# A change to a kernel

A Trainium2 kernel in raw Bass. Each change is traced through the code before it is run; then its result is given, and at the end why.

## The inputs

From the reference program:

~~~python
D_MODEL = 1024
BATCH = 1
SEQ = 1024
DEPTH = 2
DEC_BATCH = 8
DEC_SEQ = 4
PAST_LEN = 4096
PAGE_SIZE = 128
N_MIXERS = 2
HEAD_DIM = 64
A_HEADS = 12
A_KV_HEADS = 4
A_GROUP = A_HEADS // A_KV_HEADS
WINDOW = 128
BLOCK = 128
W_BUF = min(WINDOW, PAST_LEN)
B_WIDTH = 768
B_GROUPS = 4
B_GROUP_DIM = B_WIDTH // B_GROUPS
CHUNK = 128
X_HEADS = 4
X_WIDTH = X_HEADS * HEAD_DIM
N_MEM = 256
D_FF = 2816
CONV_W = 3
N_A = (DEPTH + 1) // 2
N_B = DEPTH // 2
A_Q = A_HEADS * HEAD_DIM
A_KV = A_KV_HEADS * HEAD_DIM
A_IN = A_Q + 2 * A_KV + X_WIDTH
A_OUT = A_Q + X_WIDTH
B_IN = 2 * B_WIDTH + X_WIDTH
B_OUT = B_WIDTH + X_WIDTH
EPS = 1e-6
NEG = -1e30
kernel_name = 'swa_sink_gmlp_chunk_memattn_convffn_step'
~~~

The reference program's inputs, by name, type and shape:

~~~text
x_prompt: float32 [1, 1024, 1024]
x_sample: float32 [8, 4, 1024]
cache_win_k: float32 [1, 8, 128, 4, 64]
cache_win_v: float32 [1, 8, 128, 4, 64]
cache_mem_k: float32 [2, 8, 256, 4, 64]
cache_mem_v: float32 [2, 8, 256, 4, 64]
state_conv: float32 [2, 8, 2, 2816]
mem_prompt: float32 [1, 256, 1024]
norm1_g: float32 [2, 1024]
norm2_g: float32 [2, 1024]
mem_norm_g: float32 [2, 1024]
w_in_a: float32 [1, 1024, 1536]
q_norm_a: float32 [1, 64]
k_norm_a: float32 [1, 64]
sinks_a: float32 [1, 12]
w_out_a: float32 [1, 1024, 1024]
w_in_b: float32 [1, 1024, 1792]
v_norm_b: float32 [1, 768]
w_s_b: float32 [1, 4, 128, 128]
b_s_b: float32 [1, 4, 128]
w_out_b: float32 [1, 1024, 1024]
w_mem_kv: float32 [2, 1024, 512]
xq_norm: float32 [2, 64]
xk_norm: float32 [2, 64]
w_ffn_in: float32 [2, 1024, 5632]
conv_w: float32 [2, 3, 2816]
conv_b: float32 [2, 2816]
w_down: float32 [2, 2816, 1024]
~~~

## The kernel

This version passes the check below. Parts that the changes do not touch are left out, as marked.

~~~python
from contextlib import ExitStack
import concourse.bass as bass
from concourse import mybir
F32 = mybir.dt.float32
F32R = mybir.dt.float32r
ACT = mybir.ActivationFunctionType
ALU = mybir.AluOpType
AX = mybir.AxisListType.X
P = 128
D_MODEL = 1024
KD = D_MODEL // P
SEQ = 1024
DEC_BATCH = 8
DEC_SEQ = 4
TS = DEC_BATCH * DEC_SEQ
T = TS + SEQ
NCH = 3
CH = T // NCH
BLOCK = 128
NB = SEQ // BLOCK
HD = 64
A_KV = 4
N_MEM = 256
D_FF = 2816
NF = D_FF // P
NG = NF // 2
EPS = 1e-6
# ... lines 28 to 34 stand in the diff
R_OUTB = R_INB + IN_B
R_FFN[1] = R_OUTB + OUT_U
S_INA = N_MEMU
S_OUTA = S_INA + IN_A
S_FFN = [S_OUTA + OUT_U, 0]
S_INB = S_FFN[0] + FFN_UNITS
S_OUTB = S_INB + IN_B
S_FFN[1] = S_OUTB + OUT_U
N_STREAM = S_FFN[1] + FFN_UNITS
SEL_ALL = 10
# ... lines 45 to 51 stand in the diff
    return list(range(IN_A)) if layer == 0 else [12, 13, *range(6, 12), *range(6)]
def stat_tiles(layer):
# ... lines 54 to 57 left out
    return [(q // NCH, q % NCH, 1 + q % 5, q - 4 if q >= 5 else None) for q in range(30)]
def spread_b(q):
# ... lines 60 to 69 stand in the diff
        out += [("swa", q, 2 * b) for q in range(6) for b in range(NB // 2)]
    return out
def item(layer, n):
    kind, q, b = item_pairs(layer)[n // 2]
# ... lines 74 to 85 left out
CUT_ORDER = ([6, 7, 0, 1, 2, 3, 4, 5], [0, 1, 2, 3, 4, 5, 6, 7])
# ... lines 87 to 92 left out
def hybrid_step(nc, d, o, slopes):
    ctx = ExitStack()
    with ctx:
        cursor = [(nc.sbuf_base + 31) // 32 * 32]
        def size(shape):
            n = 4
            for s in shape[1:]:
                n *= s
            return (n + 31) // 32 * 32
        def put(name, shape, dt=F32):
            t = nc.alloc_sbuf_tensor_at(name, shape, dt, offset=cursor[0])
            cursor[0] += size(shape)
            return t
        def sem(name):
            return ctx.enter_context(nc.semaphore(name))
        x = put("x", [P, KD, T])
        raw = put("raw", [P, 2, D_MODEL])
        w_hi = put("w_hi", [P, 2, D_MODEL], F32R)
        w_lo = put("w_lo", [P, 2, D_MODEL], F32R)
        ident = put("ident", [P, P])
        sel = put("sel", [P, NSEL, 32])
        gain = put("gain", [P, 6, KD])
        hgain = put("hgain", [P, 6])
        qgain = put("qgain", [P, 3])
        vgain = put("vgain", [P, 6])
        cols = put("cols", [P, 8])
        sink_p = put("sink_p", [P, 12])
        sink_s = put("sink_s", [P, 3])
# ... lines 121 to 128 stand in the diff
        h_hi = put("h_hi", [P, KD, T], F32R)
        h_lo = put("h_lo", [P, KD, T], F32R)
        r_at = cursor[0]
        cursor[0] = h_at
# ... lines 133 to 137 left out
        s_p = put("s_p", [P, 4, N_MEM])
# ... lines 139 to 170 stand in the diff
        bias = put("bias", [P, 2, 2, 256])
        stat = put("stat", [P, 4, 3, 2])
# ... lines 173 to 176 left out
        cursor[0] = r_at + 10 * size([P, T])
        p_t = put("p_t", [P, 2, 2 * 2 * P])
        cursor[0] = keep_at
# ... lines 180 to 185 left out
        cursor[0] = gate_at
        vn_tok = put("vn_tok", [P, 2, 768])
        mixed = put("mixed", [P, 2, 6 * P])
        cursor[0] = gate_at
# ... lines 190 to 192 left out
        cursor[0] = end_b
# ... lines 194 to 196 left out
        cursor[0] = r_at
# ... lines 198 to 204 left out
        assert cursor[0] <= keep_at - size([P, NSEL, P])
        top = nc.sbuf_usable_end // 32 * 32
        cursor[0] = top - (2 * size([P, T]) + size([P, 4, CH]) + 2 * size([P, CH]))
# ... lines 208 to 213 stand in the diff
        rb = put("rb", [P, T])
        assert mix_at + size([P, 2, T]) <= rb_at and gate_at + size([P, 2, T]) <= rb_at
        assert end_a <= top and end_b <= top, (end_a, end_b, top)
        ps = ctx.enter_context(nc.psum_tensor("ps", [P, 8, 512], F32))
        def banks(b, n, width):
# ... lines 219 to 225 stand in the diff
        hi_cut = sem("hi_cut")
        prepped = sem("units_prepared")
# ... lines 228 to 233 stand in the diff
        recip = sem("rstd_written")
        spread = sem("rstd_spread")
        rb_taken = sem("rstd_of_tokens_written")
        h_cut = sem("h_high_parts")
        h_ready = sem("h_low_parts")
        outs = sem("outputs_written")
        state_stored = sem("conv_state_written")
# ... lines 241 to 253 stand in the diff
        for l in range(2):
            names = ("z_sq", "z_stat", "z_root", "z_rstd", "z_spread", "z_normed", "turned", "turned_taken",
# ... lines 256 to 260 left out
            mx.append({n: sem(f"{n}{l}") for n in names if l == 1 or n not in gate_names})
        a_pre, c0_done, conv1, conv_done, silued, c_scaled, g_cut, g_done = (
            [sem(f"{n}{l}") for l in range(2)] for n in
            ("prefix_copied", "conv_started", "conv_tap1", "conv_done", "silu_done", "silu_scaled", "g_high",
             "g_ready"))
# ... lines 266 to 287 stand in the diff
                sp.dma_start(s_k[:, i, :, 0:BLOCK], d["s_k"][:, i]).then_inc(m["caches"], 16)
            sp.dma_start(s_mk[0][:, :, :, :], d["s_mk"][0]).then_inc(m["caches"], 16)
            sp.wait_ge(freed[0], 3 * ((R_INA + IN_A) // 2))
            sp.wait_ge(freed[1], 3 * ((R_INA + IN_A) // 2))
            sp.dma_start(o["win_v_p"], z[:, 10:12, T - BLOCK:T]).then_inc(v_stored, 16)
# ... lines 293 to 307 left out
        def _(pool):
            def low(slot, n, hi, lo):
                pool.wait_ge(hi_cut, n + 1)
                pool.tensor_tensor(lo, raw[:, slot], hi.bitcast(F32), ALU.subtract).then_inc(prepped, 1)
            def low_up(n, slot_n, slot_r):
                low(slot_n, n, w_hi[:, slot_r], w_lo[:, slot_r])
            def low_down(n, slot_n, q):
                low(slot_n, n, d_hi[:, q], d_lo[:, q])
# ... lines 316 to 324 stand in the diff
                with pool.Fori(0, pairs) as i:
# ... lines 326 to 352 left out
            for l in range(2):
# ... lines 354 to 371 left out
                def sample_step(step):
# ... lines 373 to 378 left out
                    if step == "memory norm":
                        pool.wait_ge(m["s_recip"], 3 if l == 0 else 1)
                        v = s_p[:, 3, :]
                        pool.tensor_scalar(v, v, ss[:, 5, 3:4], 1.0, ALU.mult, ALU.mult).then_inc(m["s_normed"], 1)
                if l == 0:
                    pool.wait_ge(m["z_normed"], 30)
                    make_bias(0)
                    make_bias(1)
                pool.memset(sp_pad[:, :, :], 0.0).then_inc(m["ppad_zeroed"], 1)
                for it, (kind, q, b) in enumerate(item_pairs(l)):
# ... lines 389 to 411 left out
        def _(pe):
            def products(out, hi_w, lo_w, hi_x, lo_x, ks, first=True, last=True, landed=None):
                ins = None
                for n, k in enumerate(ks):
                    if landed is not None:
                        landed(k)
                    a, b = hi_w(k), lo_w(k)
                    pe.matmul(out, a, hi_x(k), start=(first and n == 0), stop=False)
# ... lines 420 to 445 stand in the diff
                mm.then_inc(ssq_sum, 1)
            def norm_spread(w, c):
                pe.wait_ge(recip, w + 1)
                if c == 2:
                    pe.wait_ge(rb_taken, NCH * w + 1)
                pe.matmul(ps[:, 6 + c % 2, 0:CH], sel_t[32 * c:32 * c + 32, SEL_ALL, :], rstd[32 * c:32 * c + 32, :],
                          start=True, stop=True).then_inc(spread, 1)
            def first_units(w, n, r, early=None):
                unit(n, r, 0, w=w)
                norm_stat(w)
                def after(c):
                    if c == 1:
                        norm_spread(w, 0)
                        norm_spread(w, 1)
# ... lines 460 to 484 stand in the diff
                    for t in range(4):
                        mm = pe.matmul(ps[0:32, 7, 0:N_MEM], sel[:, t, :], mk_sq[:, t, :], start=(t == 0),
                                       stop=(t == 3))
                    mm.then_inc(mem_st, 1)
                if u in (3, 4):
                    pe.wait_ge(mem_rs, 2)
                    if u == 4:
                        pe.wait_ge(mem_kn, 2)
                    for t in range(2 * (u - 3), 2 * (u - 3) + 2):
                        pe.matmul(ps[:, 7, (t % 2) * N_MEM:(t % 2 + 1) * N_MEM], sel_t[0:32, t, :], mem_rstd[:, :],
                                  start=True, stop=True).then_inc(mem_bc, 1)
                if u in (5, 6):
                    l = u - 5
                    if u == 5:
                        pe.wait_ge(mem_kn, 4)
                    else:
                        pe.wait_ge(mem_vd, 1)
                    for kc in range(2):
                        for t in range(2):
                            mm = pe.transpose(ps[:, 7, (kc * 2 + t) * P:(kc * 2 + t + 1) * P],
                                              mv_t[:, 2 * l + t, kc * P:(kc + 1) * P], ident[:, :])
                    mm.then_inc(mem_vt, 1)
            def mixer_stats(l, tiles, m, t):
                idx = tiles.index(t)
                pe.wait_ge(m["z_sq"], idx + 1)
                zs = z_sq if l == 0 else z_sq1
                for c in range(NCH):
                    mm = pe.matmul(ps[32 * c:32 * c + 32, 6, 0:CH], sel[:, sel_of(l, t), :],
                                   zs[:, idx % 2, c * CH:(c + 1) * CH], start=(idx == 0),
                                   stop=(idx == len(tiles) - 1), skip_group_check=True)
                mm.then_inc(m["z_stat"], 1)
# ... lines 516 to 699 left out
            for l in range(2):
# ... lines 701 to 724 stand in the diff
                            pe.wait_ge(m["turned_taken"], q - 1)
                        bank = 7 if q % 2 == 0 else 0
                        for b in ([2 * q, 2 * q + 1] if q < 4 else [8]):
                            w, t0 = (BLOCK, TS + b * BLOCK) if b < 8 else (TS, 0)
# ... lines 729 to 796 left out
        @block.scalar
# ... lines 798 to 810 stand in the diff
                    act.wait_ge(*free)
                if turn is not None:
                    act.wait_ge(consts, 16 * NCONST)
                scopy(dst, raw[:, slot]).then_inc(hi_cut, 1)
            def high_up(n, r):
                high_of_unit(n, n % 2, w_hi[:, r % 2], (proj, 3 * (r - 1)) if r >= 2 else None)
            def square(w, e):
                oo, c = e // NCH, e % NCH
                src = x[:, oo, c * CH:(c + 1) * CH]
                if oo == 0:
                    if w >= 1:
                        act.wait_ge(ssq_sum, w)
# ... lines 823 to 883 stand in the diff
                    act.activation(mem_root_t[:, :], ps[0:32, 7, 0:N_MEM], ACT.Sqrt, bias=cols[0:32, 0:1],
                                   scale=1.0 / HD).then_inc(mem_root, 1)
                if u in (5, 6):
                    l = u - 5
                    act.wait_ge(mem_vt, l + 1)
                    scopy(mem_v[:, l, :, :], ps[:, 7, :].rearrange("p (k f) -> p k f", k=2)).then_inc(mem_vd, 1)
                if u == 6:
                    act.wait_ge(mem_kn, 4)
                    act.dma_start(o["mem_k"], mem_k[:, :, :]).then_inc(outs, 16)
                    n_out[0] += 1
# ... lines 894 to 1044 left out
            for l in range(2):
                m = mx[l]
# ... lines 1047 to 1060 stand in the diff
                        act.activation(z[:, t, :], z[:, t, :], ACT.Gelu).then_inc(m["gelud"], 1)
                    if t in tiles:
                        if l == 1 and t < 12:
                            act.wait_ge(m["gelud"], u - 1)
                        if u >= 2:
# ... lines 1066 to 1072 stand in the diff
                                       scale=cols[0:96, 1 + l:2 + l]).then_inc(m["z_root"], 1)
                if l == 0:
                    for q in range(5):
                        act.wait_ge(m["turned"], q + 1)
                        bank = 7 if q % 2 == 0 else 0
# ... lines 1078 to 1131 left out
            for oo in range(KD):
                act.wait_ge(dn_added, 24 * (2 * NG - 1) + 3 * (oo + 1))
                act.dma_start(o["y"][:, oo], x[:, oo]).then_inc(outs, 16)
# ... lines 1135 to 1152 stand in the diff
                STT(out=h_lo[:, k, cs], in0=x[:, k, cs], scalar=gain[:, g_i, k:k + 1], in1=h_hi[:, k, cs].bitcast(F32),
                    op0=ALU.mult, op1=ALU.subtract).then_inc(h_ready, 1)
# ... lines 1155 to 1189 stand in the diff
                    dve.reciprocal(mem_rstd[:, :], mem_root_t[:, :]).then_inc(mem_rs, 1)
# ... lines 1191 to 1197 stand in the diff
                m = mx[l]
# ... lines 1199 to 1437 left out
            for l in range(2):
                m = mx[l]
# ... lines 1440 to 1456 stand in the diff
                            dve.wait_ge(m["z_spread"], q + 1)
                            for t in for_tiles:
                                zz = z[:, t, cs]
                                g_c = vgain[:, t - 6:t - 5] if t < 12 else qgain[:, 2:3]
                                STT(out=zz, in0=zz, scalar=g_c, in1=ps[:, bank, 0:CH], op0=ALU.mult,
                                    op1=ALU.mult).then_inc(m["z_normed"], 1)
# ... lines 1463 to 1471 stand in the diff
                        t, c = q // NCH, q % NCH
                        g_c = qgain[:, 0:1] if t < 6 else hgain[:, 1:2] if t < 8 else qgain[:, 1:2]
                        dve.wait_ge(m["z_spread"], q + 1)
# ... lines 1475 to 1532 left out
    stream = []
# ... lines 1534 to 1552 left out
    tiles = lambda v: v.reshape(-1, P).T
    twice = lambda v: np.concatenate([v, v])
    gain = np.stack([tiles(a[n][l]) for n in ("norm1_g", "norm2_g", "mem_norm_g") for l in range(2)], 1)
    hgain = np.stack([twice(v) for v in (a["q_norm_a"][0], a["k_norm_a"][0], a["xq_norm"][0], a["xq_norm"][1],
                                         a["xk_norm"][0], a["xk_norm"][1])], 1)
# ... lines 1558 to 1561 left out
    cols = np.zeros((P, 8), f4)
# ... lines 1563 to 1568 left out
    sel = np.zeros((P, NSEL, 32), f4)
# ... lines 1570 to 1573 left out
    sel_t = np.tile(sel.transpose(2, 1, 0), (3, 1, 1))
# ... lines 1575 to 1583 left out
    ws = a["w_s_b"][0]
# ... lines 1585 to 1595 left out
        "vgain": tiles(a["v_norm_b"][0]), "cols": cols,
# ... lines 1597 to 1627 left out
    mem = lambda v: np.stack([rows(v[:, 2 * l:2 * l + 2]) for l in range(2)]).reshape(2, 1, N_MEM, 4, HD)
    state = g["state"].transpose(0, 3, 2, 1).reshape(2, 18, D_FF)
    outs = (
        y[TS:].reshape(1, SEQ, D_MODEL), y[:TS].reshape(DEC_BATCH, DEC_SEQ, D_MODEL),
        win(rows(g["win_k_p"])), win(rows(g["win_v_p"])),
        rows(g["chunk_p"]).reshape(1, 1, BLOCK, 768),
        mem(g["mem_k"]), mem(g["mem_v"]),
        state[:, 16:].reshape(2, 1, 2, D_FF),
# ... lines 1636 to 1640 left out
~~~

## The check

Each version is built for the chip and then run in the instruction-level simulator with its race detector on. The run must end, and the outputs must be finite and agree with the reference within bounds. A version can fail by a data race, a semaphore race, a deadlock, NaN or inf, wrong values, a read of memory that it has not written, or a refusal by the build. The simulator fills memory that was never written with NaN and refuses most reads of bytes that still belong to an earlier tile. The race detector takes semaphore waits and drains, with what follows from them, as order. Queue order serves between TensorE's matmuls and transposes, except in the row-tile case below; on another engine it does not order a compute instruction's write after an earlier compute instruction's read, whatever the distance. It also counts as data races, when nothing orders them, two engines on one PSUM bank and 32-partition quadrant, reads included; two matmuls from different row tiles of one tiling mode into one bank and quadrant; and two Pool instructions in which different Q7 cores both read or both write the same 16 partitions, the cores being counted from each operand's start partition. A wait on an engine's compute instruction covers its earlier compute instructions. Most reads of SBUF or PSUM bytes last written under another tensor's name are refused, padding included.

## Change 1, to the kernel above

~~~diff
--- before.py
+++ after.py
@@ -28,7 +28,7 @@
 N_MEMU = 8
 IN_A, IN_B, OUT_U = 12, 14, 8
 FFN_UNITS = 3 * NF
-R_INA = N_MEMU
+R_INA = 0
 R_OUTA = R_INA + IN_A
 R_FFN = [R_OUTA + OUT_U, 0]
 R_INB = R_FFN[0] + 2 * NF
@@ -45,7 +45,6 @@
 ALL_ROW = 20
 NSEL = 11
 N_SSQ = (KD - 1) * NCH
-X_PIECES = [0, 0, 3, 6, 9, 12, 16, 20, 24]
 RING = 4
 KEYS_S = BLOCK + TS
 def unit_tiles(layer):
@@ -60,10 +59,14 @@
     parts = [6 * (i + 1) if i < NCH else 18 + i - NCH + 1 for i in range(9)]
     s_i, for_tiles = (SEL_ALL, list(range(6, 12))) if q < NCH else (q // NCH - 1, [11 + q // NCH])
     return s_i, q % NCH, 6 + q % 2, parts[q - 2] if q >= 2 else None, for_tiles
-def piece(w, e):
-    return (e % NCH, e // NCH) if w == 0 else (e // KD, e % KD)
-def piece_index(w, c, k):
-    return NCH * k + c if w == 0 else KD * c + k
+def piece(e):
+    return e // KD, e % KD
+FRONT = [("in", 0), ("in", 1)]
+for _u in range(2, IN_A):
+    FRONT.append(("in", _u))
+    if _u < 6:
+        FRONT += [("mem", 2 * (_u - 2)), ("mem", 2 * (_u - 2) + 1)]
+FRONT_X = [(0, 0), (1, 0), (0, 1), (1, 1), (0, 2), (1, 2)]
 def item_pairs(layer):
     out = [("mem", p, 2 * b) for p in range(2) for b in range(NB // 2)]
     if layer == 0:
@@ -121,8 +124,16 @@
         nsink_p = put("nsink_p", [P, 12])
         nsink_s = put("nsink_s", [P, 3])
         conv_c = put("conv_c", [P, 2, NF, 4])
+        state_at = cursor[0]
         state_in = put("state_in", [P, NF, 16])
+        state_out_at = cursor[0]
         state_out = put("state_out", [P, NF, 18])
+        state_end = cursor[0]
+        cursor[0] = state_at
+        mem_root_t = put("mem_root_t", [32, N_MEM])
+        cursor[0] = state_out_at
+        mem_rstd = put("mem_rstd", [32, N_MEM])
+        cursor[0] = state_end
         mem_k = put("mem_k", [P, 4, N_MEM])
         mem_v = put("mem_v", [P, 2, 2, 256])
         h_at = cursor[0]
@@ -139,32 +150,35 @@
         sp_pad = put("sp_pad", [P, 5, 256])
         assert cursor[0] <= r_at
         cursor[0] = r_at
-        mem_x = put("mem_x", [P, KD, N_MEM])
-        hm_hi = [put(f"hm_hi{l}", [P, KD, N_MEM], F32R) for l in range(2)]
-        hm_lo = [put(f"hm_lo{l}", [P, KD, N_MEM], F32R) for l in range(2)]
-        Z_OVER_MEM = (cursor[0] - r_at) // size([P, T])
-        mem_ssq = put("mem_ssq", [P, N_MEM])
-        mem_root_t = put("mem_root_t", [32, N_MEM])
-        mem_rstd = put("mem_rstd", [32, N_MEM])
-        mem_rb = put("mem_rb", [P, N_MEM])
-        mk_raw = put("mk_raw", [P, 4, N_MEM])
-        mk_sq = put("mk_sq", [P, 4, N_MEM])
-        mv_t = put("mv_t", [P, 4, N_MEM])
-        mem_end = cursor[0]
-        cursor[0] = r_at
         z = put("z", [P, IN_B, T])
         assert cursor[0] <= r_at + 50688 + 9216
         cursor[0] = r_at + size([P, IN_A, T])
+        v_tok_at = cursor[0]
         v_tok = put("v_tok", [P, NB + 1, 256])
-        assert mem_end <= cursor[0]
         sel_t = put("sel_t", [3 * 32, NSEL, P])
         keep_at = cursor[0]
         nd_p = put("nd_p", [P, 2 * BLOCK])
         nd_s = put("nd_s", [P, KEYS_S])
         mix_at = cursor[0]
         z_sq = put("z_sq", [P, 2, T])
-        cursor[0] = mix_at
-        mem_sq = put("mem_sq", [P, KD, N_MEM])
+        hole_at = cursor[0]
+        mv_t = put("mv_t", [P, 4, N_MEM])
+        mem_rb = put("mem_rb", [P, N_MEM])
+        hole_end = cursor[0]
+        cursor[0] = v_tok_at
+        mem_x = put("mem_x", [P, KD, N_MEM])
+        cursor[0] = r_at
+        x_sq = put("x_sq", [P, KD, T])
+        cursor[0] = r_at + 8 * size([P, T])
+        hm_hi = put("hm_hi", [P, KD, N_MEM], F32R)
+        hm_lo = put("hm_lo", [P, KD, N_MEM], F32R)
+        assert cursor[0] <= r_at + IN_A * size([P, T])
+        cursor[0] = r_at + 6 * size([P, T])
+        mem_sq = put("mem_sq", [P, 2, N_MEM])
+        mem_ssq = put("mem_ssq", [P, N_MEM])
+        assert cursor[0] <= r_at + 7 * size([P, T])
+        cursor[0] = r_at + 7 * size([P, T])
+        mk_sq = put("mk_sq", [P, 4, N_MEM])
         cursor[0] = mix_at
         s_exp = put("s_exp", [P, RING, 2, 258])
         s_raw = put("s_raw", [P, 2, 2, 258])
@@ -208,6 +222,7 @@
         assert cursor[0] >= mix_at, (cursor[0], mix_at)
         ssq = put("ssq", [P, T])
         sq_ring = put("sq_ring", [P, 4, CH])
+        assert hole_at >= mix_at + size([P, 2, T]) and hole_end <= cursor[0]
         root = put("root", [96, CH])
         rstd = put("rstd", [96, CH])
         rb_at = cursor[0]
@@ -219,7 +234,8 @@
             return ps[:, b:b + n, :].rearrange("p b n -> p (b n)")[:, 0:width]
         consts = sem("consts_landed")
         consts2 = sem("sel_t_landed")
-        x_landed = [sem(f"x_landed{j}") for j in range(4)]
+        gain_landed = sem("gain_landed")
+        x_landed = [sem(f"x_landed{j}") for j in range(NCH)]
         mem_landed = sem("mem_landed")
         state_landed = sem("state_landed")
         raw_landed = [sem(f"raw_landed{s}") for s in range(2)]
@@ -228,6 +244,7 @@
         proj = sem("chunks_projected")
         freed = [sem(f"chunks_taken{s}") for s in range(2)]
         squared = sem("squares_written")
+        squared_x = sem("x_squares_written")
         ssq_added = sem("squares_added")
         ssq_sum = sem("square_sums")
         rooted = sem("roots_written")
@@ -241,13 +258,14 @@
         neg = sem("constants_derived")
         v_stored = sem("window_v_stored")
         n_out = [0]
-        mem_sqd, mem_sum, mem_st, mem_root, mem_rs, mem_bc = (sem(f"mem_{n}") for n in
-            ("squared", "summed", "stat", "root", "rstd", "spread"))
+        mem_sqd, mem_add, mem_st, mem_root, mem_rs, mem_bc = (sem(f"mem_{n}") for n in
+            ("squared", "squares_added", "stat", "root", "rstd", "spread"))
         mem_hc, mem_hr = (sem(f"mem_h_{n}") for n in ("high", "ready"))
         mem_rbt, mem_stored = sem("mem_rstd_of_tokens_written"), sem("mem_v_stored")
         mem_kn, mem_vt = sem("mem_k_normed"), sem("mem_v_turned")
         mem_vd = sem("mem_v_taken")
         mem_ksq = sem("mem_k_squared")
+        mem_proj, mem_taken = sem("mem_projected"), sem("mem_projections_taken")
         mx = []
         gate_names = ("gate_in", "masked", "gate_turned", "gate_taken", "gate_mixed", "gate_biased", "gate_mult",
                       "gelud")
@@ -266,22 +284,24 @@
         dn_done, dn_added = sem("down_projected"), sem("down_added")
         zeroed = sem("conv_padding_zeroed")
         st_copied = sem("conv_state_copied")
-        CONST_LOADS = [("ident", ident), ("sel", sel), ("gain", gain), ("hgain", hgain), ("vgain", vgain),
+        CONST_LOADS = [("ident", ident), ("sel", sel), ("hgain", hgain), ("vgain", vgain),
                        ("cols", cols), ("sink_p", sink_p), ("sink_s", sink_s), ("conv_c", conv_c),
                        ("nd_p", nd_p), ("nd_s", nd_s)]
         NCONST = len(CONST_LOADS)
         block = ctx.enter_context(nc.Block())
         @block.sync
         def _(sp):
-            for s in range(2):
-                sp.dma_start(raw[:, s], d["w"][s]).then_inc(raw_landed[s], 16)
+            for n, (kind, q) in enumerate(FRONT):
+                if n >= 2:
+                    sp.wait_ge(prepped, n - 1)
+                sp.dma_start(raw[:, n % 2], d["w"][S_INA + q if kind == "in" else q]).then_inc(raw_landed[n % 2], 16)
             def stream(i0, i1):
                 with sp.Fori(i0, i1) as i:
                     for s in range(2):
                         sp.wait_ge(prepped, 2 * i + s - 1)
                         sp.dma_start(raw[:, s:s + 1], d["w"][bass.ds(2 * i + s, 1)].rearrange("o p n -> p o n")) \
                           .then_inc(raw_landed[s], 16)
-            stream(1, (S_OUTA + 2) // 2)
+            stream(S_OUTA // 2, (S_OUTA + 2) // 2)
             m = mx[0]
             sp.wait_ge(proj, 3 * (R_INA + IN_A))
             for i in range(2):
@@ -316,9 +336,9 @@
             def add_squares(w, parts):
                 for p in parts:
                     c = p % NCH
-                    pool.wait_ge(squared, (N_SSQ + NCH) * w + NCH + p + 1)
+                    pool.wait_ge(squared, (N_SSQ + NCH) * (w - 1) + NCH + p + 1)
                     if p >= NCH:
-                        pool.wait_ge(ssq_added, N_SSQ * w + p - 2)
+                        pool.wait_ge(ssq_added, N_SSQ * (w - 1) + p - 2)
                     ch = ssq[:, c * CH:(c + 1) * CH]
                     pool.tensor_tensor(ch, ch, sq_ring[:, p % 4], ALU.add).then_inc(ssq_added, 1)
             def low_pairs(n0, pairs):
@@ -420,26 +440,28 @@
                     pe.matmul(out, a, lo_x(k), start=False, stop=False)
                     ins = pe.matmul(out, b, hi_x(k), start=False, stop=(last and n == len(ks) - 1))
                 return ins
-            def unit(n, r, slot, w=None, early=None, after=None, cut=None):
+            def chunk(slot, ws, c, ks, landed):
+                t0 = c * CH
+                products(ps[:, 3 * slot + c, 0:CH],
+                         lambda k: w_hi[:, ws, k * P:(k + 1) * P], lambda k: w_lo[:, ws, k * P:(k + 1) * P],
+                         lambda k: h_hi[:, k, t0:t0 + CH], lambda k: h_lo[:, k, t0:t0 + CH], ks, landed=landed) \
+                    .then_inc(proj, 1)
+            def unit(n, r, slot, w=None, early=None, after=None, cut=None, ws=None):
                 pe.wait_ge(prepped, n + 1)
                 for c in range(NCH):
                     pe.wait_ge(freed[slot], 3 * r + c - 2)
                     if early is not None:
                         early(c)
-                    t0 = c * CH
-                    landed = None if w is None else \
-                        (lambda k: pe.wait_ge(h_ready, KD * NCH * w + piece_index(w, c, k) + 1))
-                    products(ps[:, 3 * slot + c, 0:CH],
-                             lambda k: w_hi[:, slot, k * P:(k + 1) * P], lambda k: w_lo[:, slot, k * P:(k + 1) * P],
-                             lambda k: h_hi[:, k, t0:t0 + CH], lambda k: h_lo[:, k, t0:t0 + CH],
-                             range(KD) if cut is None else CUT_ORDER[cut],
-                             landed=landed if cut is None else
-                             (lambda k: pe.wait_ge(mx[cut]["o_done"], KD * c + CUT_ORDER[cut].index(k) + 1))) \
-                        .then_inc(proj, 1)
+                    if cut is not None:
+                        chunk(slot, slot, c, CUT_ORDER[cut],
+                              lambda k: pe.wait_ge(mx[cut]["o_done"], KD * c + CUT_ORDER[cut].index(k) + 1))
+                    else:
+                        chunk(slot, slot if ws is None else ws, c, range(KD), None if w is None else
+                              (lambda k: pe.wait_ge(h_ready, KD * NCH * w + KD * c + k + 1)))
                     if after is not None:
                         after(c)
             def norm_stat(w):
-                pe.wait_ge(ssq_added, N_SSQ * (w + 1))
+                pe.wait_ge(ssq_added, N_SSQ * w)
                 for c in range(NCH):
                     mm = pe.matmul(ps[32 * c:32 * c + 32, 7, 0:CH], sel[:, SEL_ALL, :], ssq[:, c * CH:(c + 1) * CH],
                                    start=True, stop=True)
@@ -460,25 +482,45 @@
                     if c == 2:
                         norm_spread(w, 2)
                 unit(n + 1, r, 1, early=early, after=after)
-            pe.wait_ge(consts, 16 * NCONST)
-            for r in range(N_MEMU):
-                l, s = r // 4, r % 2
-                pe.wait_ge(prepped, r + 1)
-                if r >= 2:
-                    pe.wait_ge(freed[s], 3 * (r // 2))
+            def x_squares(ks):
+                for k in ks:
+                    pe.wait_ge(squared_x, NCH * (k + 1))
+                    for c in range(NCH):
+                        mm = pe.matmul(ps[32 * c:32 * c + 32, 7, 0:CH], sel[:, SEL_ALL, :],
+                                       x_sq[:, k, c * CH:(c + 1) * CH], start=(k == 0), stop=(k == KD - 1),
+                                       skip_group_check=True)
+                if ks[-1] == KD - 1:
+                    mm.then_inc(ssq_sum, 1)
+            def mem_unit(n, r, u):
+                l, bank = r // 4, 3 * ((u + 1) % 2) + r % 2
+                pe.wait_ge(prepped, n + 1)
+                if r % 2 == 0:
+                    pe.wait_ge(freed[(u + 1) % 2], 3 * ((u + 1) // 2))
                 landed = (lambda k: pe.wait_ge(mem_hr, KD * l + k + 1)) if r % 4 == 0 else None
-                products(ps[:, 3 * s, 0:N_MEM], lambda k: w_hi[:, s, k * P:(k + 1) * P],
-                         lambda k: w_lo[:, s, k * P:(k + 1) * P], lambda k: hm_hi[l][:, k, :],
-                         lambda k: hm_lo[l][:, k, :], range(KD), landed=landed).then_inc(proj, 3)
-                if r == 0:
-                    pe.wait_ge(mem_sum, 1)
-                    pe.matmul(ps[0:32, 6, 0:N_MEM], sel[:, SEL_ALL, :], mem_ssq[:, :], start=True, stop=True) \
-                        .then_inc(mem_st, 1)
-                if r == 1:
-                    pe.wait_ge(mem_rs, 1)
-                    pe.wait_ge(consts2, 16)
-                    pe.matmul(ps[:, 7, 0:N_MEM], sel_t[0:32, SEL_ALL, :], mem_rstd[:, :], start=True, stop=True) \
-                        .then_inc(mem_bc, 1)
+                products(ps[:, bank, 0:N_MEM], lambda k: w_hi[:, n % 2, k * P:(k + 1) * P],
+                         lambda k: w_lo[:, n % 2, k * P:(k + 1) * P], lambda k: hm_hi[:, k, :],
+                         lambda k: hm_lo[:, k, :], range(KD), landed=landed).then_inc(mem_proj, 1)
+            def mem_stat():
+                pe.wait_ge(rb_taken, 3)
+                pe.wait_ge(mem_add, KD - 1)
+                pe.matmul(ps[0:32, 7, 0:N_MEM], sel[:, SEL_ALL, :], mem_ssq[:, :], start=True, stop=True) \
+                    .then_inc(mem_st, 1)
+            def mem_spread():
+                pe.wait_ge(mem_rs, 1)
+                pe.matmul(ps[:, 7, 0:N_MEM], sel_t[0:32, SEL_ALL, :], mem_rstd[:, :], start=True, stop=True) \
+                    .then_inc(mem_bc, 1)
+            def front():
+                for q, (u, c) in enumerate(FRONT_X):
+                    pe.wait_ge(prepped, u + 1)
+                    chunk(u, u, c, range(KD), lambda k: pe.wait_ge(h_ready, KD * c + k + 1))
+                    if q == 3:
+                        pe.wait_ge(consts, 16 * NCONST)
+                        x_squares(range(0, 4))
+                    if q == 4:
+                        x_squares(range(4, 8))
+                pe.wait_ge(consts2, 16)
+                for c in range(NCH):
+                    norm_spread(0, c)
             def memory_step(u):
                 if u == 2:
                     pe.wait_ge(mem_ksq, 4)
@@ -701,24 +743,42 @@
                 m = mx[l]
                 s0, r0, nu = (S_INA, R_INA, IN_A) if l == 0 else (S_INB, R_INB, IN_B)
                 tiles = stat_tiles(l)
-                first_units(2 * l, s0, r0 // 2)
-                for u in range(2, nu):
-                    def after(c):
-                        q = NCH * (u - (IN_B - 3)) + c
-                        s_i, _, bank, need, _ = spread_b(q)
-                        pe.wait_ge(m["z_rstd"], 1)
-                        if need is not None:
-                            pe.wait_ge(m["z_normed"], need)
-                        pe.matmul(ps[:, bank, 0:CH], sel_t[32 * c:32 * c + 32, s_i, :], rstd[32 * c:32 * c + 32, :],
-                                  start=True, stop=True).then_inc(m["z_spread"], 1)
-                    unit(s0 + u, (r0 + u) // 2, u % 2, after=after if l == 1 and u >= IN_B - 3 else None)
-                    if u - 2 < len(tiles):
-                        mixer_stats(l, tiles, m, tiles[u - 2])
-                    if l == 0:
-                        memory_step(u)
+                if l == 0:
+                    front()
+                    for n, (kind, q) in enumerate(FRONT):
+                        if n >= 2 and kind == "in":
+                            def after(c):
+                                if q == 2 and c == 0:
+                                    mem_stat()
+                                if q == 2 and c == 2:
+                                    mem_spread()
+                            def early(c):
+                                if 3 <= q <= 6 and c < 2:
+                                    pe.wait_ge(mem_taken, 2 * (q - 3) + c + 1)
+                            unit(n, q // 2, q % 2, early=early, after=after, ws=n % 2)
+                            if q - 2 < len(tiles):
+                                mixer_stats(l, tiles, m, tiles[q - 2])
+                            memory_step(q - 4)
+                        elif n >= 2:
+                            mem_unit(n, q, 2 + q // 2)
+                else:
+                    first_units(2 * l, s0, r0 // 2)
+                    for u in range(2, nu):
+                        def after(c):
+                            q = NCH * (u - (IN_B - 3)) + c
+                            s_i, _, bank, need, _ = spread_b(q)
+                            pe.wait_ge(m["z_rstd"], 1)
+                            if need is not None:
+                                pe.wait_ge(m["z_normed"], need)
+                            pe.matmul(ps[:, bank, 0:CH], sel_t[32 * c:32 * c + 32, s_i, :],
+                                      rstd[32 * c:32 * c + 32, :], start=True, stop=True).then_inc(m["z_spread"], 1)
+                        unit(s0 + u, (r0 + u) // 2, u % 2, after=after if u >= IN_B - 3 else None)
+                        if u - 2 < len(tiles):
+                            mixer_stats(l, tiles, m, tiles[u - 2])
                 if l == 0:
                     for q in range(5):
                         if q == 0:
+                            pe.wait_ge(mem_vd, 2)
                             pe.wait_ge(freed[0], 3 * ((R_INA + IN_A) // 2))
                             pe.wait_ge(freed[1], 3 * ((R_INA + IN_A) // 2))
                         if q >= 2:
@@ -798,13 +858,14 @@
         def _(act):
             def scopy(out, in_):
                 return act.activation(out, in_, ACT.Copy)
-            act.dma_start(mem_x[:, :, :], d["mem_t"]).then_inc(mem_landed, 16)
+            act.dma_start(gain[:, :, :], d["gain"]).then_inc(gain_landed, 16)
+            for c in range(NCH):
+                act.dma_start(x[:, :, c * CH:(c + 1) * CH], d["x_t"][:, :, c * CH:(c + 1) * CH]) \
+                    .then_inc(x_landed[c], 16)
             for name, t in CONST_LOADS:
                 act.dma_start(t[:], d[name]).then_inc(consts, 16)
+            act.dma_start(mem_x[:, :, :], d["mem_t"]).then_inc(mem_landed, 16)
             act.dma_start(sel_t[:, :, :], d["sel_t"]).then_inc(consts2, 16)
-            def load_x(j):
-                act.dma_start(x[:, 2 * j:2 * j + 2, :], d["x_t"][:, 2 * j:2 * j + 2, :]).then_inc(x_landed[j], 16)
-            load_x(0)
             def high_of_unit(n, slot, dst, free=None, turn=None):
                 act.wait_ge(raw_landed[slot], 16 * (n // 2 + 1 if turn is None else turn))
                 if free is not None:
@@ -823,61 +884,74 @@
                     act.activation(ssq[:, c * CH:(c + 1) * CH], src, ACT.Square).then_inc(squared, 1)
                 else:
                     p = e - NCH
-                    if N_SSQ * w + p >= 4:
-                        need = N_SSQ * w + p - 3 if p >= 4 else N_SSQ * w
+                    if N_SSQ * (w - 1) + p >= 4:
+                        need = N_SSQ * (w - 1) + p - 3 if p >= 4 else N_SSQ * (w - 1)
                         act.wait_ge(ssq_added, need)
                     act.activation(sq_ring[:, p % 4], src, ACT.Square).then_inc(squared, 1)
-            def norm_root(w, n, r):
+            def norm_root(w, n=None, r=None):
                 act.wait_ge(ssq_sum, w + 1)
                 act.wait_ge(outs, 16 * n_out[0])
                 act.activation(root[:, :], ps[0:96, 7, 0:CH], ACT.Sqrt, bias=cols[0:96, 0:1],
                                scale=1.0 / D_MODEL).then_inc(rooted, 1)
-                high_up(n, r)
+                if n is not None:
+                    high_up(n, r)
                 for c in range(NCH):
                     act.wait_ge(spread, NCH * w + c + 1)
                     scopy(rb[:, c * CH:(c + 1) * CH], ps[:, 6 + c % 2, 0:CH]).then_inc(rb_taken, 1)
             def high_of_h(w, e):
-                c, k = piece(w, e)
+                c, k = piece(e)
                 g_i = (0, 2, 1, 3)[w]
                 cs = slice(c * CH, (c + 1) * CH)
                 act.activation(h_hi[:, k, cs], x[:, k, cs], ACT.Copy, scale=gain[:, g_i, k:k + 1]) \
                     .then_inc(h_cut, 1)
-            for n in range(2):
-                high_up(n, n)
-            load_x(1)
-            act.wait_ge(mem_landed, 16)
+            def high_front(n):
+                free = None
+                if n >= 2:
+                    kind, q = FRONT[n - 2]
+                    free = (proj, 5 if q == 0 else 3 * (q + 1)) if kind == "in" else (mem_proj, q + 1)
+                high_of_unit(n, n % 2, w_hi[:, n % 2], free)
+            def high_of_mem(l):
+                act.wait_ge(mem_landed, 16)
+                if l == 1:
+                    act.wait_ge(mem_proj, 4)
+                for k in range(KD):
+                    act.activation(hm_hi[:, k, :], mem_x[:, k, :], ACT.Copy, scale=gain[:, 4 + l, k:k + 1]) \
+                        .then_inc(mem_hc, 1)
+            high_front(0)
+            high_front(1)
+            act.wait_ge(gain_landed, 16)
+            for e in range(KD * NCH):
+                if e % KD == 0:
+                    act.wait_ge(x_landed[e // KD], 16)
+                high_of_h(0, e)
+            for k in range(KD):
+                for c in range(NCH):
+                    cs = slice(c * CH, (c + 1) * CH)
+                    act.activation(x_sq[:, k, cs], x[:, k, cs], ACT.Square).then_inc(squared_x, 1)
+            high_front(2)
+            act.wait_ge(ssq_sum, 1)
+            high_of_mem(0)
             act.wait_ge(consts, 16 * NCONST)
-            for l in range(2):
-                for k in range(KD):
-                    act.activation(hm_hi[l][:, k, :], mem_x[:, k, :], ACT.Copy, scale=gain[:, 4 + l, k:k + 1]) \
-                        .then_inc(mem_hc, 1)
-                if l == 0:
-                    act.activation(mem_sq[:, :, :], mem_x[:, :, :], ACT.Square).then_inc(mem_sqd, 1)
-                    load_x(2)
-            load_x(3)
-            for r in range(N_MEMU):
-                if r == 0:
-                    act.wait_ge(mem_st, 1)
-                    act.activation(mem_root_t[:, :], ps[0:32, 6, 0:N_MEM], ACT.Sqrt, bias=cols[0:32, 0:1],
-                                   scale=1.0 / D_MODEL).then_inc(mem_root, 1)
-                high_up(r + 2, r + 2)
-                if r == 0:
-                    act.wait_ge(mem_bc, 1)
-                    scopy(mem_rb[:, :], ps[:, 7, 0:N_MEM]).then_inc(mem_rbt, 1)
-                for e in range(X_PIECES[r], X_PIECES[r + 1]):
-                    if e % 6 == 0:
-                        act.wait_ge(x_landed[e // 6], 16)
-                    high_of_h(0, e)
-                for e in range(X_PIECES[r], X_PIECES[r + 1]):
-                    square(0, e)
-            act.wait_ge(freed[0], 12)
-            act.wait_ge(freed[1], 12)
-            act.dma_start(o["mem_v"], mv_t[:, :, :]).then_inc(mem_stored, 16)
-            for t in range(4):
-                act.activation(mk_sq[:, t, :], mk_raw[:, t, :], ACT.Square).then_inc(mem_ksq, 1)
-            act.dma_start(o["win_k_s"][:, 0:BLOCK - DEC_SEQ], d["cache_k"][:, DEC_SEQ:BLOCK]).then_inc(outs, 16)
-            act.dma_start(o["win_v_s"][:, 0:BLOCK - DEC_SEQ], d["cache_v"][:, DEC_SEQ:BLOCK]).then_inc(outs, 16)
-            n_out[0] += 2
+            norm_root(0)
+            high_front(3)
+            for k in range(KD):
+                if k >= 3:
+                    act.wait_ge(mem_add, k - 2)
+                act.activation(mem_ssq[:, :] if k == 0 else mem_sq[:, k % 2, :], mem_x[:, k, :], ACT.Square) \
+                    .then_inc(mem_sqd, 1)
+            def mem_part(n, r):
+                if r == 3:
+                    high_of_mem(1)
+                if r == 5:
+                    act.wait_ge(mem_taken, 6)
+                    for t in range(4):
+                        act.activation(mk_sq[:, t, :], mem_k[:, t, :], ACT.Square).then_inc(mem_ksq, 1)
+                if r == 7:
+                    act.wait_ge(mem_taken, 8)
+                    act.dma_start(o["mem_v"], mv_t[:, :, :]).then_inc(mem_stored, 16)
+                    act.dma_start(o["win_k_s"][:, 0:BLOCK - DEC_SEQ], d["cache_k"][:, DEC_SEQ:BLOCK]).then_inc(outs, 16)
+                    act.dma_start(o["win_v_s"][:, 0:BLOCK - DEC_SEQ], d["cache_v"][:, DEC_SEQ:BLOCK]).then_inc(outs, 16)
+                    n_out[0] += 2
             def memory_step(u):
                 if u == 2:
                     act.wait_ge(mem_st, 2)
@@ -1047,14 +1121,29 @@
                 tiles = stat_tiles(l)
                 nu, r0 = (IN_A, R_INA) if l == 0 else (IN_B, R_INB)
                 zs = z_sq if l == 0 else z_sq1
-                norm_root(2 * l, (S_INA, S_INB)[l] + 2, r0 + 2)
                 if l == 1:
+                    norm_root(2, S_INB + 2, r0 + 2)
                     for name, t in (("ws_t", ws_t), ("ws4", ws4), ("bb", bb), ("bb4", bb4)):
                         act.dma_start(t[:, :, :], d[name]).then_inc(m["gate_in"], 16)
-                for u in range(nu):
+                for n, (kind, u) in enumerate(FRONT if l == 0 else [("in", v) for v in range(IN_B)]):
                     r = r0 + u
-                    if u >= 1:
-                        high_up((S_INA, S_INB)[l] + u + 2, r + 2)
+                    if l == 0 and n >= 2:
+                        if u == 2 and kind == "in":
+                            act.wait_ge(mem_st, 1)
+                            act.activation(mem_root_t[:, :], ps[0:32, 7, 0:N_MEM], ACT.Sqrt, bias=cols[0:32, 0:1],
+                                           scale=1.0 / D_MODEL).then_inc(mem_root, 1)
+                        if n + 2 < len(FRONT):
+                            high_front(n + 2)
+                        else:
+                            high_up(S_INA + u + 2, r + 2)
+                        if u == 2 and kind == "in":
+                            act.wait_ge(mem_bc, 1)
+                            scopy(mem_rb[:, :], ps[:, 7, 0:N_MEM]).then_inc(mem_rbt, 1)
+                    if l == 1 and u >= 1:
+                        high_up(S_INB + u + 2, r + 2)
+                    if kind == "mem":
+                        mem_part(n, u)
+                        continue
                     t = unit_tiles(l)[u]
                     act.wait_ge(freed[u % 2], 3 * (r // 2) + 3)
                     if l == 1 and t < 12:
@@ -1066,7 +1155,7 @@
                             act.wait_ge(m["z_stat"], u - 1)
                         act.activation(zs[:, u % 2, :], z[:, t, :], ACT.Square).then_inc(m["z_sq"], 1)
                     if l == 0:
-                        memory_step(u)
+                        memory_step(u - 4)
                     if u == len(tiles) + 1:
                         act.wait_ge(m["z_stat"], len(tiles))
                         act.activation(root[:, :], ps[0:96, 6, 0:CH], ACT.Sqrt, bias=cols[0:96, 0:1],
@@ -1135,18 +1224,13 @@
                 n_out[0] += 1
             act.wait_ge(outs, 16 * n_out[0])
             act.wait_ge(v_stored, 16)
+            act.wait_ge(mem_stored, 16)
             act.wait_ge(state_stored, 32)
         @block.vector
         def _(dve):
             TT, TSC, STT = dve.tensor_tensor, dve.tensor_scalar, dve.scalar_tensor_tensor
-            dve.wait_ge(consts, 16 * NCONST)
-            TSC(nsink_p[:, :], sink_p[:, :], -1.0, None, ALU.mult).then_inc(neg, 1)
-            TSC(nsink_s[:, :], sink_s[:, :], -1.0, None, ALU.mult).then_inc(neg, 1)
-            TSC(qgain[:, 0:1], hgain[:, 0:1], HD ** -0.5, None, ALU.mult).then_inc(neg, 1)
-            TSC(qgain[:, 1:3], hgain[:, 2:4], HD ** -0.5, None, ALU.mult).then_inc(neg, 1)
-            dve.wait_ge(neg, 4)
             def low_of_h(w, e):
-                c, k = piece(w, e)
+                c, k = piece(e)
                 g_i = (0, 2, 1, 3)[w]
                 cs = slice(c * CH, (c + 1) * CH)
                 dve.wait_ge(h_cut, KD * NCH * w + e + 1)
@@ -1155,35 +1239,41 @@
             def norm_rstd(w):
                 dve.wait_ge(rooted, w + 1)
                 dve.reciprocal(rstd[:, :], root[:, :]).then_inc(recip, 1)
-            for l in range(2):
+            def low_of_mem(l):
                 for k in range(KD):
                     dve.wait_ge(mem_hc, KD * l + k + 1)
-                    STT(out=hm_lo[l][:, k, :], in0=mem_x[:, k, :], scalar=gain[:, 4 + l, k:k + 1],
-                        in1=hm_hi[l][:, k, :].bitcast(F32), op0=ALU.mult, op1=ALU.subtract).then_inc(mem_hr, 1)
-                if l == 0:
-                    dve.wait_ge(mem_sqd, 1)
-                    dve.tensor_reduce(mem_ssq[:, :], mem_sq[:, :, :].rearrange("p k t -> p t k"), AX, ALU.add) \
-                        .then_inc(mem_sum, 1)
-            def add_square(p):
-                c = p % NCH
-                dve.wait_ge(squared, NCH + p + 1)
-                if p >= NCH:
-                    dve.wait_ge(ssq_added, p - 2)
-                ch = ssq[:, c * CH:(c + 1) * CH]
-                TT(ch, ch, sq_ring[:, p % 4], ALU.add).then_inc(ssq_added, 1)
-            dve.wait_ge(mem_root, 1)
-            dve.reciprocal(mem_rstd[:, :], mem_root_t[:, :]).then_inc(mem_rs, 1)
-            dve.wait_ge(mem_rbt, 1)
-            for r in range(N_MEMU):
-                l, q = r // 4, r % 4
-                dve.wait_ge(proj, 3 * (r + 1))
-                dst = mk_raw if q < 2 else mv_t
-                TT(dst[:, 2 * l + q % 2, :], ps[:, 3 * (r % 2), 0:N_MEM], mem_rb[:, :], ALU.mult) \
-                    .then_inc(freed[r % 2], 3)
-                for e in range(X_PIECES[r], X_PIECES[r + 1]):
-                    low_of_h(0, e)
-                for e in range(max(NCH, X_PIECES[r]), X_PIECES[r + 1]):
-                    add_square(e - NCH)
+                    STT(out=hm_lo[:, k, :], in0=mem_x[:, k, :], scalar=gain[:, 4 + l, k:k + 1],
+                        in1=hm_hi[:, k, :].bitcast(F32), op0=ALU.mult, op1=ALU.subtract).then_inc(mem_hr, 1)
+            def add_mem_squares():
+                for k in range(1, KD):
+                    dve.wait_ge(mem_sqd, k + 1)
+                    if k >= 2:
+                        dve.wait_ge(mem_add, k - 1)
+                    TT(mem_ssq[:, :], mem_ssq[:, :], mem_sq[:, k % 2, :], ALU.add).then_inc(mem_add, 1)
+            def mem_rstd_of_tokens():
+                dve.wait_ge(mem_root, 1)
+                dve.reciprocal(mem_rstd[:, :], mem_root_t[:, :]).then_inc(mem_rs, 1)
+            def take_mem(r):
+                l, q, u = r // 4, r % 4, 2 + r // 2
+                dve.wait_ge(mem_rbt, 1)
+                dve.wait_ge(mem_proj, r + 1)
+                dst = mem_k if q < 2 else mv_t
+                TT(dst[:, 2 * l + q % 2, :], ps[:, 3 * ((u + 1) % 2) + r % 2, 0:N_MEM], mem_rb[:, :], ALU.mult) \
+                    .then_inc(mem_taken, 1)
+                if r == 3:
+                    low_of_mem(1)
+            dve.wait_ge(gain_landed, 16)
+            for e in range(KD * NCH):
+                if e % KD == 0:
+                    dve.wait_ge(x_landed[e // KD], 16)
+                low_of_h(0, e)
+            dve.wait_ge(mem_landed, 16)
+            low_of_mem(0)
+            dve.wait_ge(consts, 16 * NCONST)
+            TSC(nsink_p[:, :], sink_p[:, :], -1.0, None, ALU.mult).then_inc(neg, 1)
+            TSC(nsink_s[:, :], sink_s[:, :], -1.0, None, ALU.mult).then_inc(neg, 1)
+            TSC(qgain[:, 0:1], hgain[:, 0:1], HD ** -0.5, None, ALU.mult).then_inc(neg, 1)
+            TSC(qgain[:, 1:3], hgain[:, 2:4], HD ** -0.5, None, ALU.mult).then_inc(neg, 1)
             def memory_step(u):
                 if u == 2:
                     dve.wait_ge(mem_root, 2)
@@ -1191,7 +1281,7 @@
                 if u in (3, 4):
                     dve.wait_ge(mem_bc, 2 * (u - 3) + 3)
                     for t in range(2 * (u - 3), 2 * (u - 3) + 2):
-                        STT(out=mem_k[:, t, :], in0=mk_raw[:, t, :], scalar=hgain[:, 4 + t // 2:5 + t // 2],
+                        STT(out=mem_k[:, t, :], in0=mem_k[:, t, :], scalar=hgain[:, 4 + t // 2:5 + t // 2],
                             in1=ps[:, 7, (t % 2) * N_MEM:(t % 2 + 1) * N_MEM], op0=ALU.mult, op1=ALU.mult) \
                             .then_inc(mem_kn, 1)
             def fill(l, pad, tile):
@@ -1440,17 +1530,19 @@
                 tiles = stat_tiles(l)
                 nu, r0 = (IN_A, R_INA) if l == 0 else (IN_B, R_INB)
                 norm_rstd(2 * l)
-                for u in range(nu):
-                    if l == 0 and u == Z_OVER_MEM:
-                        dve.wait_ge(mem_vt, 2)
-                        dve.wait_ge(mem_stored, 16)
+                for n, (kind, u) in enumerate(FRONT if l == 0 else [("in", v) for v in range(IN_B)]):
+                    if kind == "mem":
+                        take_mem(u)
+                        continue
                     for c in range(NCH):
-                        dve.wait_ge(proj, 3 * (r0 + u) + c + 1)
+                        dve.wait_ge(proj, FRONT_X.index((u, c)) + 1 if l == 0 and u < 2 else 3 * (r0 + u) + c + 1)
                         if u == 0:
                             dve.wait_ge(rb_taken, NCH * 2 * l + c + 1)
                         cs = slice(c * CH, (c + 1) * CH)
                         TT(z[:, unit_tiles(l)[u], cs], ps[:, 3 * (u % 2) + c, 0:CH], rb[:, cs], ALU.mult) \
                             .then_inc(freed[u % 2], 1)
+                        if l == 0 and u == 2 and c == 0:
+                            mem_rstd_of_tokens()
                         if l == 1 and u >= IN_B - 3:
                             q = NCH * (u - (IN_B - 3)) + c
                             _, _, bank, _, for_tiles = spread_b(q)
@@ -1463,9 +1555,12 @@
                     if l == 1 and u == IN_B - 4:
                         dve.wait_ge(m["z_root"], 1)
                         dve.reciprocal(rstd[:, :], root[:, :]).then_inc(m["z_rstd"], 1)
+                    if l == 0 and u == 1:
+                        add_mem_squares()
                     if l == 0:
-                        memory_step(u)
+                        memory_step(u - 4)
                 if l == 0:
+                    dve.wait_ge(neg, 4)
                     dve.wait_ge(m["z_root"], 1)
                     dve.reciprocal(rstd[:, :], root[:, :]).then_inc(m["z_rstd"], 1)
                     for q in range(30):
~~~

### Trace

1. Hunks in order.
   - R_INA goes 8 to 0. X_PIECES goes; FRONT (20 entries) and FRONT_X (6 chunks) come.
   - mem_root_t and mem_rstd move onto state_in and state_out.
   - The mem block under z is split: mem_x on v_tok, x_sq on z[0..7], hm_hi and hm_lo (now single) on z[8..11], mem_sq and mem_ssq on z[6], mk_sq on z[7]. mv_t and mem_rb go into a "hole" after z_sq. mk_raw goes; mem_k takes its place.
   - New semaphores: gain_landed, squared_x, mem_add, mem_proj, mem_taken. x_landed becomes one per chunk.
   - SP loads in FRONT order. Pool's square counts use w-1. PE gains front, mem_unit, mem_stat and mem_spread. ACT and DVE follow FRONT.
   - DVE's waits `mem_vt, 2` and `mem_stored, 16` at Z_OVER_MEM go. ACT's last lines gain `act.wait_ge(mem_stored, 16)`.

2. Space, in bytes, relative to the aligned base.
   - x, raw, w_hi, w_lo: 58368. Constants up to conv_c bring 61504; state_in 1408 and state_out 1600 bring 64512; mem_k and mem_v bring 72704. h_hi and h_lo put r_at at 140288.
   - v_tok_at is r_at + 50688 = 190976; sel_t starts at 200192; keep_at = 205824; nd_p and nd_s give mix_at = 207488. z_sq takes 8448, so hole_at = 215936 and hole_end = 221056.
   - The area at the top is 2*4224 + 5632 + 2816 = 16896. ssq spans top-16896 to top-12672; sq_ring ends at top-7040.
   - The old assert needs top >= 224384; the new one, `hole_end <= cursor[0]`, needs top >= 228096. With 224 KiB (229376) this leaves 1280 bytes for the base. The values of nc.sbuf_base and nc.sbuf_usable_end are not printed, so a refusal stays possible but is not shown.
   - The assert is taken after sq_ring is placed, so the hole is allowed to lie over sq_ring.

3. Is the weight stream consistent? FRONT holds in0, in1, in2, mem0, mem1, in3, mem2, mem3, in4, mem4, mem5, in5, mem6, mem7, in6..in11: 20 entries, S_OUTA = 20. `stream(10, 11)` goes on with n = 20 and 21. high_front's frees: n=2 waits `proj` 5, and (0,2) is the fifth chunk of FRONT_X; n=3 waits 6; n=4 waits proj 9; n=5 waits mem_proj 1. in10 sits at n=18, slot 0, and `high_up(20, 12)` waits proj 33, its end. Counts agree. Pool's calls of low_up are left out.

4. Can the front deadlock?
   - ACT cuts 24 pieces, DVE lowers 24, then ACT writes 24 x_sq chunks. PE runs chunks 1 to 4, x_squares 0..3, chunk 5, x_squares 4..7, chunk 6. ACT's `ssq_sum, 1` needs nothing later from ACT.
   - norm_root(0) needs PE; norm_spread needs `recip` 1, which DVE gives after low_of_mem(0). That needs mem_hc, written earlier by ACT.
   - mem squares: k=3 waits mem_add 1, supplied by DVE after u == 1, which needs proj 6 and rb_taken 3, both already met. mem_stat waits mem_add 7. mem_spread waits mem_rs, which DVE gives after u=2, c=0, with mem_root posted by ACT before high_front(4).
   No cycle is met.

5. PSUM of the mem units. mem0: u=2, bank 3, waits `freed[1]` 3, which is unit 1. mem2: bank 0, freed[0] 6, which is units 0 and 2. mem6: u=5, bank 0, freed[0] 9. in3's early waits mem_taken 1 and 2; in6's wait 7 and 8. Bank 7: the x statistic is read by ACT before recip; norm_spread(0,1) is taken before mem_stat, by rb_taken 3; mem_spread follows mem_rs; memory_step(2) follows mem_ksq, which ACT posts after mem_rbt. Closed.

6. Are the overlays on z ordered? z[0] is written after rb_taken, which follows ssq_sum and so all reads of x_sq. z[6] waits proj of in6, and PE read mem_ssq long before, at in2. z[7] waits proj of in7, and PE issues memory_step(2), which reads mk_sq, before that unit. z[8] waits proj of in8, after mem7. ACT's rewrite of hm_hi waits mem_proj 4; PE had waited mem_hr, which covers DVE's reads. v_tok is written after "turned", far behind the last read of mem_x. These close.

7. Constants. gain: ACT and DVE both wait gain_landed. cols: ACT waits consts before norm_root(0). qgain: `dve.wait_ge(neg, 4)` now stands before its first printed use in layer 0. sel and sel_t are covered by consts and consts2. The load of state_in over mem_root_t is in left-out lines, so that order cannot be judged.

8. Which waits went with the removed block? DVE used to wait mem_stored before overwriting the mem area, and from there every later writer was ordered behind the store of mem_v. Now the store is issued in mem_part(r == 7): `act.dma_start(o["mem_v"], mv_t[:, :, :]).then_inc(mem_stored, 16)`. The only printed wait on mem_stored is ACT's, among its very last lines. Who writes mv_t's bytes before that?
   - mv_t: mix_at + 8448 to mix_at + 12544.
   - `cursor[0] = mix_at`, then s_exp: 4*2*258*4 = 8256, then s_raw: 2*2*258*4 = 4128, so s_raw spans mix_at + 8256 to mix_at + 12384. It covers nearly all of mv_t. Its writers are in left-out lines.
   - sq_ring: top-12672 to top-7040. With top at most 229376, sq_ring starts no higher than 216704, before the end of mv_t, at 220032 plus the base; the assert puts its end beyond the hole. So sq_ring overlaps mv_t. Its writer is printed: `act.activation(sq_ring[:, p % 4], src, ACT.Square)`, for w = 1 as layer 0's output is squared.

9. Does anything else order the store before those writes? `act.wait_ge(outs, 16 * n_out[0])` does not: in `norm_root(0)` it waits for 0, and in `norm_root(1)` it stands after the w = 1 squares into sq_ring. PE's reads of mv_t are ordered by mem_vt, but PE's transposes say nothing of the DMA's read. Issue on ACT's queue is no completion: the Trainium skill's DMA page says that the ordering an author has is the completion semaphore, and that DMAs finish independently on 16 engines. A left-out line could wait mem_stored, but in the version before, mv_t lay at r_at + 53248, over v_tok, where the removed DVE wait already served, and no printed line needs a second one.

10. Weighing. The front's counts and banks close. The store of mem_v reads mv_t while sq_ring (printed), and very likely s_raw earlier, overwrite the same SBUF bytes with no printed wait between. The detector goes by order, not by time, so the long gap does not save it. Lesser risks: the tight assert on the hole, and the unseen load of state_in over mem_root_t. The forecast is a data race between the mem_v store's read and a later engine write.

Verdict before the run: it fails with a data race (chance of passing: 14 in 100).

### Result

The version failed with a data race.

~~~text
RaceCondition: Single-core race (core 0)
WRITE(bias_97) without proper synchronization with prior op READ(mv_t_86) that updates mem_v_stored to 16, but this WRITE only waited on mem_v_stored >= 0. The prior op is SDMA packets on HWDGE queue of Activation (qActDynamicHW) engines 0,1,2,3,4,5,6,7,8,9,10,11,12,13,14,15 (#16 on engine 0).
Prior Instruction I-8858 : ACT DMACopy wait:S[mem_projections_taken]>=8 out=[dt.float32@out_mem_v_set:[[1024, 128], [1, 1024]]] in=[dt.float32@mv_t_86_set:[[1024, 128], [1, 1024]]] queue=qActDynamicHW mode=Copy oob_is_err=True cce_op=AluOpType.bypass single_packet=False ant_dge_precooked=True  update:S[mem_v_stored]+=16
Current Instruction I-281 :  PL TensorScalarPtr wait:S[z_normed0]>=30 out=[dt.float32@bias_97_set:[[1024, 128], [1, 256]]] in=[dt.float32@nd_p_83_set:[[256, 128], [1, 256]], 0.5, 1] op0=AluOpType.mult reverse0=False op1=AluOpType.mult reverse1=False apply_transpose=False is_tensor_scalar_addr=False is_scalar_tensor_tensor=False is_tensor_tensor_scan=False negate_second_output=False  update:S[bias_made0]++1
~~~

## Trying a fix

Steps 8 and 9 found it: the mem_v store, I-8858, still reads mv_t_86 while Pool's I-281 writes bias_97 over it after z_normed0 >= 30, with mem_v_stored waited only to 0. DVE must wait mem_stored before its layer 0 norms, which come before every reuse.

~~~diff
--- before.py
+++ after.py
@@ -1562,4 +1562,5 @@
                 if l == 0:
                     dve.wait_ge(neg, 4)
+                    dve.wait_ge(mem_stored, 16)
                     dve.wait_ge(m["z_root"], 1)
                     dve.reciprocal(rstd[:, :], root[:, :]).then_inc(m["z_rstd"], 1)
~~~

Every z_normed0 increment follows the DVE wait, so Pool's bias write follows the store; s_raw and sq_ring writes come later, likely behind normed scores. The store needs only mem_taken 8, posted by DVE earlier, so no cycle arises. PE's reads of mv_t precede unit 11, whose proj DVE waits. The unseen state_in load, or a left-out writer not behind z_normed0, may still show a second race. Chance of passing: 77 in 100.

The patched version passed the check.

The run confirms that DVE's wait orders Pool's write and every later write over `mv_t` in this check; it was not run on a chip. It cures the fault, giving up overlap of the store with DVE's layer 0 norms. "come before every reuse" guessed at left-out writers. "needs only mem_taken 8" is false: ACT first meets waits such as `mem_proj` 8, in `high_front(15)`, also satisfiable before DVE's wait. No other printed place needs mending.

## Why change 1 failed

The check's rule decides: waits and what follows from them make order. `bias` follows `s_raw`, so it starts at mix_at + 12384 and shares 160 bytes with `mv_t`. Before the change `mv_t` ended at r_at + 57344, clear of it, and DVE's wait at `Z_OVER_MEM` (9) preceded its norms; the change moved `mv_t` and dropped that wait. By the Trainium skill's DMA page, the ordering a kernel author has is the completion semaphore, so on a chip a late store would send out overwritten `mem_v`.

The trace in hindsight. The forecast of the trace was right. Steps 8 and 9 decided it: step 8 listed the waits lost with the removed block and found the new place of `mv_t` under later buffers, and step 9 found no printed order in their stead.

Step 8 named `s_raw` and `sq_ring` as overlapping; the check met `bias` first, whose `put` is printed straight after `s_raw` and which step 8 left out. The sums recount correctly, among them mv_t at mix_at + 8448 and the old r_at + 53248.

Step 8 leaned on left-out writers of `s_raw`, and step 9 allowed that an unseen line might wait; the message settles that for Pool's write. The patched version shows that the tight assert of step 2, the front of step 4 and the unseen load of step 7 do no harm in this check.

To carry over. When a change moves a buffer that a DMA still reads, or deletes a wait on that DMA's semaphore, list every tensor laid over the buffer's bytes and find what orders each one's first write after the DMA's completion, be it a wait of the writer's own or one that reaches it through other waits.
